# A change to a kernel

A Trainium2 kernel in Tile. Each change is traced through the code before it is run; then its result is given, and at the end why.

## The inputs

From the reference program:

~~~python
D_MODEL = 1024
BATCH = 1
SEQ = 512
DEPTH = 2
GRID_W = 64
CTX_LEN = 256
HEAD_DIM = 64
NORM_EPS = 1e-6
POOL_WIDTH = D_MODEL // 4
POOL_WINDOWS = (2, 4, 8, 16)
POOL_GROUP = POOL_WIDTH // 4
GLA_WIDTH = D_MODEL // 4
GLA_DK = 64
GLA_DV = 64
GLA_HEADS = GLA_WIDTH // GLA_DV
GLA_GATE_RANK = 16
GLA_GATE_NORM = 16.0
GLA_CHUNK = 64
ATTN_WIDTH = D_MODEL // 2
ATTN_Q_HEADS = ATTN_WIDTH // HEAD_DIM
ATTN_KV_HEADS = ATTN_Q_HEADS // 4
ATTN_KV_WIDTH = ATTN_KV_HEADS * HEAD_DIM
Q_BLOCK = 128
ROPE_THETA = 10000.0
MLP_HIDDEN = 4 * D_MODEL
IN_SIZES = (POOL_WIDTH,
            GLA_HEADS * GLA_DK, GLA_HEADS * GLA_DK,
            GLA_WIDTH, GLA_WIDTH,
            GLA_GATE_RANK, GLA_GATE_RANK,
            ATTN_WIDTH, ATTN_KV_WIDTH, ATTN_KV_WIDTH)
IN_WIDTH = sum(IN_SIZES)
MIX_WIDTH = POOL_WIDTH + GLA_WIDTH + ATTN_WIDTH
kernel_name = "hybrid_pool_gla_gqa_prefix_dit"
_drawn_inputs = setup_inputs
def setup_inputs(seed: int = 0) -> dict:
    key = jax.random.key(seed)
    ks = jax.random.split(key, 20)
    D = D_MODEL
    nrm = lambda k, shape, scale: jax.random.normal(k, shape, jnp.float32) * scale
    return {
        "x": nrm(ks[0], (BATCH, SEQ, D), 1.0),
        "c": nrm(ks[1], (BATCH, D), 1.0),
        "ctx": nrm(ks[2], (BATCH, CTX_LEN, D), 1.0),
        "c_ctx": nrm(ks[3], (D,), 1.0),
        "w_mod": nrm(ks[4], (DEPTH, D, 6 * D), 0.5 * D ** -0.5),
        "b_mod": nrm(ks[5], (DEPTH, 6 * D), 0.01),
        "g_mix": 1.0 + nrm(ks[6], (DEPTH, D), 0.05),
        "w_in": nrm(ks[7], (DEPTH, D, IN_WIDTH), D ** -0.5),
        "w_pool": nrm(ks[8], (DEPTH, 4, POOL_GROUP, POOL_GROUP), POOL_GROUP ** -0.5),
        "s_pool": 1.0 + nrm(ks[9], (DEPTH, POOL_WIDTH), 0.1),
        "w_gate": nrm(ks[10], (DEPTH, 2, GLA_GATE_RANK, GLA_HEADS * GLA_DK), GLA_GATE_RANK ** -0.5),
        "b_gate": nrm(ks[11], (DEPTH, 2, GLA_HEADS * GLA_DK), 0.1),
        "g_gla": 1.0 + nrm(ks[12], (DEPTH, GLA_DV), 0.05),
        "g_q": 1.0 + nrm(ks[13], (DEPTH, HEAD_DIM), 0.05),
        "g_k": 1.0 + nrm(ks[14], (DEPTH, HEAD_DIM), 0.05),
        "w_out": nrm(ks[15], (DEPTH, MIX_WIDTH, D), MIX_WIDTH ** -0.5),
        "g_mlp": 1.0 + nrm(ks[16], (DEPTH, D), 0.05),
        "w_up": nrm(ks[17], (DEPTH, D, MLP_HIDDEN), D ** -0.5),
        "w_down": nrm(ks[18], (DEPTH, MLP_HIDDEN, D), MLP_HIDDEN ** -0.5),
        "g_final": 1.0 + nrm(ks[19], (D,), 0.05),
    }
def setup_inputs(seed=0):
    import zlib
    import numpy as np
    out = dict(_drawn_inputs(seed))
    spreads = {}
    factors = {'ctx': 2.845,
     'g_mix': 3.336,
     's_pool': 3.017,
     'b_gate': 8.0,
     'g_gla': 8.0,
     'g_q': 8.0,
     'g_k': 8.0,
     'g_mlp': 3.409}
    for name, (base, spread) in spreads.items():
        noise = np.random.default_rng([zlib.crc32(name.encode()), seed]).standard_normal(out[name].shape)
        drawn = base * np.exp(spread * noise) if base else spread * noise
        out[name] = __import__('jax').numpy.asarray(drawn.astype(out[name].dtype))
    for name, factor in factors.items():
        out[name] = (out[name] * factor).astype(out[name].dtype)
    return out
~~~

## The kernel

This version passes the check below. Parts that the changes do not touch are left out, as marked.

~~~python
from contextlib import ExitStack
import numpy as np
import concourse.bass as bass
import concourse.tile as tile
from concourse import mybir
from concourse.masks import make_identity
from concourse._compat import with_exitstack
F32 = mybir.dt.float32
F32R = mybir.dt.float32r
I32 = mybir.dt.int32
AF = mybir.ActivationFunctionType
ALU = mybir.AluOpType
AX = mybir.AxisListType
D = 1024
NL = 512
NC = 256
NT = NL + NC
# ... lines 18 to 25 stand in the diff
         "tttgggtttgttggttttgtttgt")
@with_exitstack
def hybrid_kernel(ctx, tc, x, c, cx, c_ctx, w_mod, b_mod, g_mix, w_in, w_pool, s_pool, w_gate, b_gate,
                  g_gla, g_q, g_k, w_out, g_mlp, w_up, w_down, g_final, k_mask, k_rope, k_edge, k_invw, out):
    nc = tc.nc
    V, A, G, T = nc.vector, nc.scalar, nc.gpsimd, nc.tensor
# ... lines 32 to 38 stand in the diff
    pb = ctx.enter_context(tc.tile_pool(name="pb", bufs=3, space=bass.MemoryType.PSUM))
    pc = ctx.enter_context(tc.tile_pool(name="pc", bufs=1, space=bass.MemoryType.PSUM))
    uid = [0]
    def nm(s):
        uid[0] += 1
# ... lines 44 to 49 stand in the diff
        return pb.tile([128, 512], F32, tag="pb", name=nm(s))
    def psC(s):
        return pc.tile([128, 512], F32, tag="pc", name=nm(s))
    def sub_lo(lo, full, hi):
        V.tensor_tensor(lo, full, hi.bitcast(F32), ALU.subtract)
    A.preload_act_table_set("natural_log_exp_and_others")
    crow = slot("crow", w=128)[0:32]
# ... lines 57 to 67 left out
    one = const.tile([128, 1], F32, name="one")
# ... lines 69 to 75 left out
    def silu(dst, src, tmp):
        V.tensor_scalar(tmp, src, -87.0, None, ALU.max)
        A.activation(tmp, tmp, AF.Exp, scale=-1.0)
        A.activation(tmp, tmp, AF.Ln, bias=one)
        A.activation(tmp, tmp, AF.Exp, scale=-1.0)
        V.tensor_tensor(dst, src, tmp, ALU.mult)
# ... lines 82 to 84 left out
    T.transpose(pcv[:, 0:32], crow, ident[0:32, 0:32])
# ... lines 86 to 89 left out
    V.tensor_tensor(sel.rearrange("p (v s) -> p v s", v=2), iv[:, 0:2, 0:2], iv[:, 2:4, 0:2], ALU.add)
# ... lines 91 to 97 left out
    def load_params(l):
        prow = slot("prow", w=128)[0:NV]
# ... lines 100 to 103 left out
        nc.scalar.dma_start(prow[22:23, 0:64], g_gla[l].unsqueeze(0))
        nc.scalar.dma_start(prow[22:23, 64:128], g_gla[l].unsqueeze(0))
        pv = psB("pv")
        T.transpose(pv[:, 0:NV], prow, ident[0:NV, 0:NV])
        V.tensor_copy(vec[:, l * NV:(l + 1) * NV], pv[:, 0:NV])
    def wload(*srcs, sl=False):
# ... lines 110 to 117 left out
        if sl:
            hi, lo = slot("whi", F32R, w=n), slot("wlo", F32R, w=n)
# ... lines 120 to 122 left out
        A.activation(hi, raw, AF.Copy)
        sub_lo(lo, raw, hi)
        return hi.rearrange("p (a b) -> p a b", b=shp[2]), lo.rearrange("p (a b) -> p a b", b=shp[2])
    def wcols(w, c0, n, ksplit, *more, sl=False):
        parts = []
        step = KT // ksplit
        for s in range(ksplit):
            parts.append(wload(*(w[s * step * 128:(s + 1) * step * 128, a:a + m].rearrange("(k p) n -> p k n", p=128)
                                 for a, m in ((c0, n),) + more), sl=sl))
        return lambda k: (parts[k // step][0][:, k % step], parts[k // step][1][:, k % step])
# ... lines 133 to 136 left out
    xD = dp.tile([NL, D], F32, name="xD")
    def modulation_round(l, r, modT):
        pm = psC("pm")
        for k in range(KT):
            yield
            for h in range(2):
# ... lines 143 to 145 left out
                for j in (2 * h, 2 * h + 1):
                    T.matmul(pm[32 * j:32 * j + 32, :], sstat[:, k, :], raw[:, (j % 2) * 512:(j % 2) * 512 + 512],
                             start=(k == 0), stop=(k == KT - 1), skip_group_check=True)
        mod_end(l, r, modT, pm)
    def mod_end(l, r, modT, pm):
# ... lines 151 to 154 left out
        V.tensor_tensor(brow, pm, brow, ALU.add)
        pt = psC("pt")
        for cc in range(4):
            T.transpose(pt[:, cc * 128:(cc + 1) * 128], brow[:, cc * 128:(cc + 1) * 128], ident)
# ... lines 159 to 165 left out
    def modulation_sums(l, r, modT, streams):
        pm = None
        for h in range(2):
            acc = [bp.tile([128, 1024], F32, tag="xn", name=nm("macc"), bufs=2) for _ in range(streams)]
            c0 = r * 2048 + h * 1024
            for k in range(KT):
# ... lines 172 to 175 left out
                for s in range(streams):
                    c_ = sstat[:, k, s:s + 1]
                    if k == 0:
                        A.activation(acc[s], raw, AF.Copy, scale=c_)
                    else:
                        V.scalar_tensor_tensor(acc[s], raw, c_, acc[s], ALU.mult, ALU.add)
            if pm is None:
                pm = psC("pm")
            for s in range(streams):
                for j in (2 * h, 2 * h + 1):
                    T.matmul(pm[32 * j:32 * j + 32, :], osel[:, s], acc[s][:, (j % 2) * 512:(j % 2) * 512 + 512],
                             start=(s == 0), stop=(s == streams - 1), skip_group_check=True)
        mod_end(l, r, modT, pm)
    def mod_vec(modT, idx, s):
        r, j0 = idx // 2, (idx % 2) * 2
        return modT[:, r, j0:j0 + 2, :, s]
# ... lines 192 to 203 left out
        A.activation(r, ss, AF.Ln, scale=1.0 / n, bias=epsc)
        A.activation(r, r, AF.Exp, scale=-0.5)
# ... lines 206 to 215 left out
        A.activation(xn, xt, AF.Square, accum_out=ss)
# ... lines 217 to 248 left out
    def fm_matmul(ps, wk, hT, nk, lat, ctxs, k0=0, k1=None):
        for k in range(k0, k1 or nk):
            wh, wl = wk(k)
            hh, hl = hT[k]
# ... lines 253 to 263 left out
    def tm_matmul(ps, t, wk, hT, nk, c0=0, n=None, k0=0, k1=None):
        for k in range(k0, k1 or nk):
            wh, wl = wk(k)
            hh, hl = hT[k]
# ... lines 268 to 271 left out
    def layer_tables(l, ta):
        L = {}
        mask = ta.tile([128, 5, 32], I32, name=nm("mask"))
# ... lines 275 to 286 left out
        for g in range(4):
            hh = 64 * (g % 2)
# ... lines 289 to 293 left out
        for i, dst in ((0, rq), (1, rk)):
            g_ = gr[:, i]
# ... lines 296 to 302 left out
        L.update(mask=mask, wg=wg, wpl=wpl, gr=gr, rq=rq, rk=rk)
# ... lines 304 to 308 left out
    def fin_scale(l, M, which):
        modT, scT, shT = M
        o = l * NV + 8 * which
        g_ = vec[:, o:o + 8].rearrange("p (j c) -> p j c", j=2)
# ... lines 313 to 338 left out
    for l in range(2):
        both = l == 0
# ... lines 341 to 343 left out
        N_ = NT if both else NL
# ... lines 345 to 348 left out
        if l == 0:
            xstack = ExitStack()
            bp = xstack.enter_context(tc.tile_pool(name="np", bufs=1))
            xT = [slot("xT") for _ in range(KT)]
            wm = w_mod[0, :, 0:2 * D].rearrange("(kk q p) (v h n) -> h kk q p v n", q=2, p=128, v=2, h=4)
            rawm = {}
            xin = {}
            def load_mod(h, kks=range(4)):
                for kk in kks:
                    rawm[h, kk] = bp.tile([128, 2, 2, 256], F32, tag="rawm", name=nm("rawm"), bufs=6)
                    for q in range(2):
                        nc.sync.dma_start(rawm[h, kk][:, q], wm[h, kk, q])
# ... lines 361 to 364 left out
            def mod_mm(h, kks=range(4)):
                if h not in pms:
                    pms[h] = psC("pm")
                for kk in kks:
                    for q in range(2):
                        for v in range(2):
                            g = 2 * q + v
                            T.matmul(pms[h][32 * g:32 * g + 32, 0:256], sstat[:, 2 * kk + q, :], rawm[h, kk][:, q, v],
                                     start=(kk == 0), stop=(kk == 3), skip_group_check=True)
            def mod_fin(h):
                brow = lay.tile([128, 512], F32, tag="brow", name=nm("brow"))[:, 0:256]
                A.activation(brow, pms[h][:, 0:256], AF.Copy)
                pt = psC("pt")
                for cc in range(2):
                    T.matmul(pt[:, cc * 4:(cc + 1) * 4], brow[:, cc * 128:(cc + 1) * 128], sel, start=True, stop=True)
                src = pt[:, 0:8].rearrange("p (c v s) -> p v c s", c=2, v=2)
                cs = slice(2 * h, 2 * h + 2)
                dst = [modT[:, 0, 2 * v + h // 2, 2 * (h % 2):2 * (h % 2) + 2, :] for v in range(2)]
                for v in range(2):
                    bias = cvec[:, 16 + 8 * v + 2 * h:18 + 8 * v + 2 * h]
                    V.tensor_tensor(dst[v], src[:, v], bias.unsqueeze(2).to_broadcast([128, 2, 2]), ALU.add)
                V.scalar_tensor_tensor(scT[:, 0, :, cs], dst[1].rearrange("p c s -> p s c"), 1.0,
                                       vec[:, cs].unsqueeze(1).to_broadcast([128, 2, 2]), ALU.add, ALU.mult)
                V.tensor_copy(shT[:, 0, :, cs], dst[0].rearrange("p c s -> p s c"))
            def scale_x(k, s):
                c0, c1 = (NL, NT) if s else (0, NL)
# ... lines 391 to 393 left out
                f = slot("f", w=c1 - c0)
                A.activation(hi[:, c0:c1], x_, AF.Identity, scale=sc_, bias=sh_)
                if s:
                    A.activation(f, x_, AF.Identity, scale=sc_, bias=sh_)
                else:
                    V.tensor_scalar(f, x_, sc_, sh_, ALU.mult, ALU.add)
                V.tensor_tensor(lo[:, c0:c1], f, hi[:, c0:c1].bitcast(F32), ALU.subtract)
# ... lines 401 to 404 left out
            def x_trans(t0, xns):
                for k2 in range(0, KT, 2):
                    ps = psB("ptr")
                    for kk in range(2):
                        for i, xn in enumerate(xns):
                            T.transpose(ps[:, kk * 256 + i * 128:kk * 256 + (i + 1) * 128],
                                        xn[:, (k2 + kk) * 128:(k2 + kk + 1) * 128], ident)
                    for kk in range(2):
                        dst = xT[k2 + kk][:, t0 * 128:t0 * 128 + 256]
                        if kk == 0:
                            A.activation(dst, ps[:, 0:256], AF.Copy)
                        else:
                            V.tensor_copy(dst, ps[:, 256:512])
# ... lines 418 to 480 left out
        mods = mod_rest(0, MODS[0]) if both else iter(())
        tstack = ExitStack()
        LT = layer_tables(l, tstack.enter_context(tc.tile_pool(name=f"ta{l}", bufs=1)))
        spoolT, bgT, gglaT, wg, wpl, gr, rq, rk, mask = (
            LT[n] for n in ("spoolT", "bgT", "gglaT", "wg", "wpl", "gr", "rq", "rk", "mask"))
        W = w_in[l]
        gstack = ExitStack()
        gp = gstack.enter_context(tc.tile_pool(name=f"gp{l}", bufs=1))
# ... lines 489 to 504 stand in the diff
        else:
            wk, wk1 = next_w
            ps, ps1 = psA("fm"), psA("fm")
            for p2 in range(2):
                fm_pair(ps, wk, hT, KT, p2)
# ... lines 510 to 513 left out
        wk = wkg if both else wcols(W, C_GV, 256, 4, (C_R, 32))
        for t in alltiles:
            if both and t < 3:
                ps = earlyt[t]
            else:
                ps = psB("tm")
                tm_matmul(ps[:, 0:288], t, wk, hT, KT)
            A.activation(GU[:, t], ps[:, 0:288], AF.Copy)
# ... lines 522 to 528 stand in the diff
        A.activation(rT, ps[0:32, 0:NT], AF.Copy)
        if l == 1:
            qk_proj(1, 0)
            qk_proj(1, 1)
        if l == 0:
            load_params(1)
            nc.scalar.dma_start(edge, k_edge)
            nc.scalar.dma_start(invw, k_invw)
        gate = [None, None]
        def gate_proj(pr):
            wk = wcols(W, C_GG + pr * 128, 128, 1)
# ... lines 540 to 546 stand in the diff
            V.tensor_scalar(tmp, gx, -87.0, None, ALU.max)
            A.activation(tmp, tmp, AF.Exp, scale=-1.0)
            A.activation(tmp, tmp, AF.Ln, bias=one)
            A.activation(tmp, tmp, AF.Exp, scale=-1.0)
            V.scalar_tensor_tensor(gx, tmp, gglaT, gx, ALU.mult, ALU.mult)
# ... lines 552 to 600 stand in the diff
                        T.transpose(ps[:, t * 128:(t + 1) * 128], kb[:, t * 128:(t + 1) * 128], ident)
                    A.activation(kbT, ps[:, 0:NT], AF.Copy)
                    order = [4, 5, 0, 1, 2, 3] if d == 0 else [5, 4, 3, 2, 1, 0]
                    st = gp.tile([128, 5, 64], F32, tag="st", name=nm("st"), bufs=3)
                    ps = psB("inc")
                    for i in range(5):
                        cc = order[i]
                        for hh in range(2):
                            T.matmul(ps[64 * hh:64 * hh + 64, i * 64:(i + 1) * 64],
                                     kbT[:, cc * 128 + 64 * hh:cc * 128 + 64 * hh + 64],
                                     GU[:, cc, pr * 128 + 64 * hh:pr * 128 + 64 * hh + 64], start=True, stop=True)
                    for i in range(5):
                        cc = order[i]
                        inc = ps[:, i * 64:(i + 1) * 64]
                        if i == 0:
                            V.tensor_copy(st[:, 0], inc)
# ... lines 617 to 693 stand in the diff
                    ds = [d for d in range(2) if (d, cc) in S0[pr]]
                    for hh in range(2):
                        rows = slice(64 * hh, 64 * hh + 64)
                        T.matmul(ps[rows, cs], GU[:, cc, pr * 128 + hh * 64:pr * 128 + hh * 64 + 64], AT[hh][:, cc],
                                 start=True, stop=not ds, skip_group_check=True)
                    for d in ds:
                        for hh in range(2):
                            rows = slice(64 * hh, 64 * hh + 64)
# ... lines 702 to 710 stand in the diff
                for cc in range(ncl):
                    T.matmul(pss[:, 2 * cc:2 * cc + 2], o2[:, cc * 128:(cc + 1) * 128], blk, start=True, stop=True)
                ss = mp.tile([128, 2 * ncl], F32, tag="ssg", name=nm("ssg"))
                V.tensor_copy(ss, pss[:, 0:2 * ncl])
                r = rstd_of(ss, 64, "rsg")
                ogl = slot("ogl")
                for c0, cn in ((0, 4), (4, 2)):
                    if c0 >= ncl:
                        continue
                    prb = psB("rg")
                    for ci in range(cn):
                        for hh in range(2):
                            T.matmul(prb[64 * hh:64 * hh + 64, ci * 128:(ci + 1) * 128],
                                     r[:, 2 * (c0 + ci) + hh:2 * (c0 + ci) + hh + 1].to_broadcast([128, 64]), ident,
                                     start=True, stop=True)
                    cs = slice(c0 * 128, (c0 + cn) * 128)
                    A.activation(ogl[:, cs], prb[:, 0:cn * 128], AF.Copy)
                    V.tensor_tensor(ogl[:, cs], ps[:, cs], ogl[:, cs], ALU.mult)
                G.tensor_tensor(ogl[:, 0:NA], ogl[:, 0:NA], gate[pr][:, 0:NA], ALU.mult)
# ... lines 730 to 736 stand in the diff
        UKt = []
        pmt = [None, None]
        def qview(t, hp):
            c0 = (t % 3) * 256 + (hp % 2) * 128
            return Uq[hp // 2][t // 3][:, c0:c0 + 128]
        def vview(t, kv):
            return UVt[0][:, t * 128 + kv * 64:t * 128 + kv * 64 + 64]
        def rope_mult(v, tab, tmp, nt, nh):
            for half in range(2):
                for z in range(2):
                    d0 = half * 32 + z * 16
                    s0 = half * 32 + (1 - z) * 16
                    G.tensor_tensor(tmp[:, :, :, d0:d0 + 16], v[:, :, :, s0:s0 + 16],
                                    tab[:, 1, :, d0:d0 + 16].unsqueeze(2).to_broadcast([128, nt, nh, 16]), ALU.mult)
            V.tensor_tensor(v, v, tab[:, 0].unsqueeze(2).to_broadcast([128, nt, nh, 64]), ALU.mult)
            V.tensor_tensor(v, v, tmp, ALU.add)
        def head_norm(v, sq, nh, post=None):
            A.activation(sq, v, AF.Square)
            ss = mp.tile([128, nh], F32, tag="ssa", name=nm("ssa"))
            V.tensor_reduce(ss, sq, AX.X, ALU.add)
            r = rstd_of(ss, 64, "rsa", post)
            V.tensor_tensor(v, v, r.unsqueeze(2).to_broadcast([128, nh, 64]), ALU.mult)
        def k_proj():
            wk = wcols(W, C_AQ + 512, 256, 2)
            UK = slot("UK")
            UKt.append(UK)
            UV = slot("UV")
            UVt.append(UV)
            for t in alltiles:
                ps = psB("tm")
                tm_matmul(ps[:, 0:256], t, wk, hT, KT)
# ... lines 768 to 774 stand in the diff
                      sq[:, 0:NL].rearrange("p (t h e) -> p t h e", h=2, e=64), 4, 2)
            kc = UK[:, NL:NT].rearrange("p (m e) -> p m e", e=64)
            V.tensor_tensor(kc, kc, gr[:, 1].unsqueeze(1).to_broadcast([128, 4, 64]), ALU.mult)
            yield
        def q_proj(cb):
            wk = wcols(W, C_AQ + cb * 256, 256, 2)
            for t in live:
                g = t // 3
                if t % 3 == 0:
                    Uq[cb][g] = slot("Uq")
                uq = Uq[cb][g]
                ps = psB("tm")
                tm_matmul(ps[:, 0:256], t, wk, hT, KT)
                A.activation(uq[:, (t % 3) * 256:(t % 3) * 256 + 256], ps[:, 0:256], AF.Copy)
# ... lines 789 to 795 stand in the diff
                    nr = nt if g == 0 else 1
                    u4 = uv_.rearrange("p (t h e) -> p t h e", h=4, e=64)
                    s4 = sq.rearrange("p (t h e) -> p t h e", h=4, e=64)
                    rope_mult(u4[:, 0:nr], rq[:, :, 3 * g:3 * g + nr], s4[:, 0:nr], nr, 4)
                    if nr < nt:
                        qc = uq[:, nr * 256:nt * 256].rearrange("p (m e) -> p m e", e=64)
                        V.tensor_tensor(qc, qc, gr[:, 0].unsqueeze(1).to_broadcast([128, (nt - nr) * 4, 64]), ALU.mult)
                    yield
        def p_proj(bp_):
            wk = wcols(W, bp_ * 128, 128, 1)
            ps = psA("fm")
            fm_matmul(ps, wk, hT, KT, True, both)
            m_ = slot("pm")
            A.activation(m_[:, 0:N_], ps[:, 0:N_], AF.Copy)
# ... lines 810 to 815 left out
        def mix_new(k):
            mixT[k] = (slot("mixh", F32R), slot("mixl", F32R))
            return mixT[k]
        def pool_thread():
            for bp_ in range(2):
                m_ = pmt[bp_]
                for d0, cn in (((0, NL), (NL, NC)) if both else ((0, NL),)):
                    w_ = cn + 16
                    pt, sa, sb = [slot("pl", w=w_) for _ in range(3)]
                    G.memset(pt[:, 0:8], 0.0)
                    G.memset(pt[:, 8 + cn:w_], 0.0)
                    G.tensor_copy(pt[:, 8:8 + cn], m_[:, d0:d0 + cn])
                    V.tensor_tensor(sa[:, 1:w_ - 1], pt[:, 0:w_ - 2], pt[:, 1:w_ - 1], ALU.add)
                    if bp_ == 0:
                        V.tensor_tensor(sb[64:128, 2:w_ - 2], sa[64:128, 1:w_ - 3], sa[64:128, 3:w_ - 1], ALU.add)
                    else:
                        V.tensor_tensor(sb[:, 2:w_ - 2], sa[:, 1:w_ - 3], sa[:, 3:w_ - 1], ALU.add)
                        V.tensor_tensor(sa[:, 4:w_ - 4], sb[:, 2:w_ - 6], sb[:, 6:w_ - 2], ALU.add)
                        V.tensor_tensor(sb[64:128, 8:w_ - 8], sa[64:128, 4:w_ - 12], sa[64:128, 12:w_ - 4], ALU.add)
                    for rows, s_ in ((slice(0, 64), sa), (slice(64, 128), sb)):
                        G.tensor_tensor(s_[rows, 8:16], s_[rows, 8:16], edge[rows, bp_, 0], ALU.mult)
                        G.tensor_tensor(s_[rows, cn:cn + 8], s_[rows, cn:cn + 8], edge[rows, bp_, 1], ALU.mult)
                        V.scalar_tensor_tensor(m_[rows, d0:d0 + cn], s_[rows, 8:8 + cn], invw[rows, bp_:bp_ + 1],
                                               pt[rows, 8:8 + cn], ALU.mult, ALU.subtract)
# ... lines 840 to 842 left out
                T.matmul(ps[:, 0:NL], wpl[:, bp_], m_[:, 0:NL], start=True, stop=True)
                if both:
                    T.matmul(ps[:, NL:NT], wpl[:, bp_], m_[:, NL:NT], start=True, stop=True)
                V.tensor_scalar(m_[:, 0:N_], ps[:, 0:N_], spoolT[:, bp_:bp_ + 1], None, ALU.mult)
                A.activation(hi[:, 0:N_], m_[:, 0:N_], AF.Copy)
                G.tensor_tensor(lo[:, 0:N_], m_[:, 0:N_], hi[:, 0:N_].bitcast(F32), ALU.subtract)
                yield
        kst = []
        def k_stack():
            ps = psA("kT")
            for t in alltiles:
                T.transpose(ps[:, t * 128:(t + 1) * 128], UKt[0][:, t * 128:(t + 1) * 128], ident)
            for kv in range(2):
                kh, kl = slot("kh", F32R), slot("kl", F32R)
                src = ps[64 * kv:64 * kv + 64, 0:NT]
                A.activation(kh[0:64], src, AF.Copy)
                sub_lo(kl[0:64], src, kh[0:64])
                A.activation(kh[64:128], src, AF.Copy)
                G.tensor_copy(kl[64:128], kl[0:64].bitcast(F32))
                kst.append((kh, kl))
        nunits = 0
        def ptiles(n):
            tag = "lo" if n % 2 else "hi"
            return [wp.tile([128, 1024], F32, tag=tag, name=nm("p"))[:, 0:NT] for _ in range(4)]
        def softmax_part(n, hp, q0, P):
            kh, kl = kst[hp // 2]
            sm = mp.tile([128, 4], F32, tag="sm", name=nm("sm"), bufs=4)
            nmx = mp.tile([128, 4], F32, tag="nmx", name=nm("nmx"), bufs=4)
            if q0 == 4:
                sc_ = psA("scc")
                for i in range(4):
                    lq = qst[2 * hp + i // 2][:, NL + (i % 2) * 128:NL + (i % 2) * 128 + 128]
                    sv = sc_[:, i * NC:(i + 1) * NC]
                    T.matmul(sv, lq, kh[:, NL:NT], start=True, stop=False)
                    T.matmul(sv, lq, kl[:, NL:NT], start=False, stop=True)
                V.tensor_reduce(nmx, sc_.rearrange("p (t k) -> p t k", t=4), AX.X, ALU.max, negate=True)
                yield
                pts = [t_[:, j * NC:(j + 1) * NC] for t_ in (slot("pcx", w=2 * NC), slot("pcx", w=2 * NC)) for j in range(2)]
                for i in range(4):
                    A.activation(pts[i], sc_[:, i * NC:(i + 1) * NC], AF.Exp, bias=nmx[:, i:i + 1], accum_out=sm[:, i:i + 1])
            else:
                pts = ptiles(n)
                for i in range(4):
# ... lines 886 to 888 left out
                    for z0, zn in ((0, NL), (NL, NC)):
                        T.matmul(sc_[:, z0:z0 + zn], lq, kh[:, z0:z0 + zn], start=True, stop=False)
                        T.matmul(sc_[:, z0:z0 + zn], lq, kl[:, z0:z0 + zn], start=False, stop=True)
                    sv = sc_[:, 0:NT]
                    V.tensor_reduce(nmx[:, i:i + 1], sv, AX.X, ALU.max, negate=True)
                    A.activation(pts[i], sv, AF.Exp, bias=nmx[:, i:i + 1], accum_out=sm[:, i:i + 1])
# ... lines 895 to 898 left out
        def value_part(n, hp, q0, P):
# ... lines 900 to 903 left out
            for ki, kt in enumerate(kts):
                pt_ = psB("pT")
                for i, p_ in enumerate(pts):
                    T.transpose(pt_[:, i * 128:(i + 1) * 128], p_[:, ki * 128:(ki + 1) * 128], ident)
                pe = slot("pe", w=512) if nunits - 1 - n < 1 else wp.tile([128, 1024], F32, tag="raw", name=nm("pe"),
                                                                          bufs=3)[:, 0:512]
                if ki % 3 < 2:
                    A.activation(pe, pt_, AF.Copy)
# ... lines 912 to 914 left out
                for hh in range(2):
                    T.matmul(av_[64 * hh:64 * hh + 64, 0:256], vst, pe[:, hh * 256:hh * 256 + 256],
# ... lines 917 to 919 left out
            for i in range(2):
                for hh in range(2):
                    T.matmul(rb_[64 * hh:64 * hh + 64, i * 128:(i + 1) * 128],
                             sm[:, 2 * hh + i:2 * hh + i + 1].to_broadcast([128, 64]), ident, start=True, stop=True)
            f = slot("f", w=512)
            rb = f[:, 256:512]
            A.activation(rb, rb_[:, 0:256], AF.Copy)
            f = f[:, 0:256]
            V.tensor_tensor(f, av_[:, 0:256], rb, ALU.mult)
            ms = slice(q0 * 128, q0 * 128 + 256)
            A.activation(mhi[:, ms], f, AF.Copy)
            G.tensor_tensor(mlo[:, ms], f, mhi[:, ms].bitcast(F32), ALU.subtract)
# ... lines 932 to 934 left out
        def q_stack(hp):
            mix_new(4 + hp)
            pq = [psB("qT"), psB("qT")] if both else [psB("qT")]
            for t in live:
                T.transpose(pq[t // 4][:, (t % 4) * 128:(t % 4 + 1) * 128], qview(t, hp), ident)
            for hh in range(2):
                qs = slot("qs", F32R)
                for i, pq_ in enumerate(pq):
                    n0, n1 = (0, NL) if i == 0 else (NL, NT)
                    src = pq_[64 * hh:64 * hh + 64, 0:n1 - n0]
                    A.activation(qs[0:64, n0:n1], src, AF.Copy)
                    sub_lo(qs[64:128, n0:n1], src, qs[0:64, n0:n1])
                qst[hp * 2 + hh] = qs
        def att_thread():
# ... lines 949 to 953 left out
            units = [(hp, q0) for hp in range(4) for q0 in ((0, 2, 4) if both else (0, 2))]
            nunits = len(units)
            prev = iter(())
            for n, (hp, q0) in enumerate(units):
                P = []
                for i, _ in enumerate(softmax_part(n, hp, q0, P)):
                    for _ in range(2 if i < 2 else 1):
                        next(prev, None)
                    yield
                run(prev)
                if q0 == 0 and hp < 3:
                    q_stack(hp + 1)
                prev = value_part(n, hp, q0, P)
                next(pool_, None)
                yield
            yield from prev
# ... lines 970 to 984 left out
        bp = xstack.enter_context(tc.tile_pool(name=f"bp{l}", bufs=1))
# ... lines 986 to 992 left out
        ga = [load_ga(l, 0, s) for s in range(2 if both else 1)]
# ... lines 994 to 996 left out
        def out_res(cb, p2, ps):
            sl = slice(cb * 256, (cb + 1) * 256)
            tmp = bp.tile([128, 512], F32, tag="rtmp", name=nm("rtmp"), bufs=2)
            t3 = tmp.rearrange("p (t d) -> p t d", t=2)
            V.tensor_tensor(t3, ps.rearrange("p (t d) -> p t d", t=2),
                            ga[0 if p2 < 2 else 1][:, sl].unsqueeze(1).to_broadcast([128, 2, 256]), ALU.mult)
            (V if cb >= 2 else G).tensor_tensor(XP[p2][:, :, sl], XP[p2][:, :, sl], t3, ALU.add)
# ... lines 1004 to 1022 left out
        ga = [load_ga(l, 1, s) for s in range(2 if both else 1)]
        NB = HID // 512
        pend = None
        def down(act, b, after=None):
            wd = [wrows(w_down[l], b * 512 + i * 128) for i in range(4)]
            def res(t, hf, ps):
                tmp = bp.tile([128, 512], F32, tag="rtmp", name=nm("rtmp"), bufs=2)
                sl = slice(hf * 512, (hf + 1) * 512)
                V.tensor_tensor(tmp, ps, ga[0 if t < 4 else 1][:, sl], ALU.mult)
                (V if b == NB - 1 and not both and t == 3 else G).tensor_tensor(X[t][:, sl], X[t][:, sl], tmp, ALU.add)
            for t in live:
                if b < NB - 1 or not both:
# ... lines 1035 to 1047 left out
        if both:
            MODS[1] = mod_tiles(1)
            mods = mod_all(1, MODS[1])
        for b in range(NB):
            act = []
            for i in range(4):
                nj = 2 if both else 4
# ... lines 1055 to 1064 left out
                                fm_pair(pss[j], wks[j], h2, KT, p2)
                    ps = pss[i]
                else:
                    wk = wcols(w_up[l], b * 512 + i * 128, 128, 1)
                    ps = psA("up")
# ... lines 1070 to 1076 stand in the diff
                act.append((ah, al))
                next(mods, None)
            if pend is not None:
                down(*pend)
            pend = (act, b)
        run(mods)
        if both:
# ... lines 1084 to 1090 left out
        else:
            gf = bp.tile([128, D], F32, tag="ga", name="gf", bufs=2)
            nc.scalar.dma_start(gf, g_final.partition_broadcast(128))
            halves = [slice(0, 512), slice(512, 1024)]
            def after(t):
                y0, y1 = slot("y", w=512), slot("y", w=512)
                ss = mp.tile([128, 2], F32, tag="ssf", name=nm("ssf"))
                sq = bp.tile([128, 512], F32, tag="full", name=nm("sqf"), bufs=2)
                c0, c1 = halves
                for h, cs in enumerate(halves):
                    A.activation(sq, X[t][:, cs], AF.Square, accum_out=ss[:, h:h + 1])
                G.tensor_tensor(y0, X[t][:, c0], gf[:, c0], ALU.mult)
                G.tensor_tensor(ss[:, 0:1], ss[:, 0:1], ss[:, 1:2], ALU.add)
                r = rstd_of(ss[:, 0:1], D, "rstd")
                A.activation(y0, y0, AF.Copy, scale=r)
                nc.scalar.dma_start(out[0, t * 128:(t + 1) * 128, c0], y0)
                V.scalar_tensor_tensor(y1, X[t][:, c1], r, gf[:, c1], ALU.mult, ALU.mult)
                nc.sync.dma_start(out[0, t * 128:(t + 1) * 128, c1], y1)
            down(*pend, after)
    xstack.close()
def _constants():
# ... lines 1112 to 1120 stand in the diff
    rope = np.zeros((2, NL, 64), f)
    for half, pos in enumerate((tok // 64, tok % 64)):
        ang = (pos.astype(f)[:, None] * inv).astype(f)
        cs, sn = np.cos(ang).astype(f), np.sin(ang).astype(f)
        o = half * 32
# ... lines 1126 to 1132 left out
    for g, w in enumerate((2, 4, 8, 16)):
        rows = slice(64 * (g % 2), 64 * (g % 2) + 64)
        invw[rows, g // 2] = 1.0 / w
# ... lines 1136 to 1138 left out
        edge[rows, g // 2, 0] = (w / cnt[:8]).astype(f)
        edge[rows, g // 2, 1] = (w / cnt[-8:]).astype(f)
    return {"k_mask": mask, "k_rope": rope, "k_edge": edge, "k_invw": invw}
_INS = ["x", "c", "ctx", "c_ctx", "w_mod", "b_mod", "g_mix", "w_in", "w_pool", "s_pool", "w_gate", "b_gate",
        "g_gla", "g_q", "g_k", "w_out", "g_mlp", "w_up", "w_down", "g_final"]
def kernel(**inputs):
# ... lines 1145 to 1150 left out
    for name, a in host.items():
        arrays[f"in_{name}_dram"] = a
        args.append(nc.dram_tensor(f"in_{name}_dram", a.shape, mybir.dt.from_np(a.dtype), kind="ExternalInput").ap())
    args.append(nc.dram_tensor("out_dram", (1, NL, D), F32, kind="ExternalOutput").ap())
# ... lines 1155 to 1158 left out
~~~

## The check

Each version is built for the chip and then run in the instruction-level simulator with its race detector on. The run must end, and the outputs must be finite and agree with the reference within bounds. A version can fail by a data race, a semaphore race, a deadlock, NaN or inf, wrong values, a read of memory that it has not written, or a refusal by the build. The simulator fills memory that was never written with NaN and refuses most reads of bytes that still belong to an earlier tile. Tile gives a tile its slot at its first write; tiles of one tag take their slots in the order in which the code first writes them, while other ready work may be reordered; a deadlock over slots is found when the kernel is built. The race detector takes semaphore waits and drains, with what follows from them, as order. Queue order serves between TensorE's matmuls and transposes, except in the row-tile case below; on another engine it does not order a compute instruction's write after an earlier compute instruction's read, whatever the distance. It also counts as data races, when nothing orders them, two engines on one PSUM bank and 32-partition quadrant, reads included; two matmuls from different row tiles of one tiling mode into one bank and quadrant; and two Pool instructions in which different Q7 cores both read or both write the same 16 partitions, the cores being counted from each operand's start partition. A wait on an engine's compute instruction covers its earlier compute instructions. Most reads of SBUF or PSUM bytes last written under another tensor's name are refused, padding included.

## Change 1, to the kernel above

~~~diff
--- before.py
+++ after.py
@@ -18,8 +18,9 @@
 KT = 8
 HID = 4096
 EPS = 1e-6
-LEVELS = (64, 32, 16, 8, 4, 2, 1)
+LEVELS = (1, 2, 4, 8, 16, 32, 64)
 C_GV, C_GG, C_R, C_AQ = 768, 1024, 1280, 1312
+GT = 5
 STEPS = ("aggaamgmagagaaagaaaamgaaaaamagaaaagaaaaaagmgaaaagamggmggmgtt"
          "mggtttmtttgttgtmgtggtttgtttgttmgtmtgttmgtt",
          "ggggagaggaaagaaggaaaaaagaaaagaaaggaagaaggatatgatttttgaatgttg"
@@ -32,7 +33,7 @@
     const = ctx.enter_context(tc.tile_pool(name="const", bufs=1))
     lay = ctx.enter_context(tc.tile_pool(name="lay", bufs=1))
     wp = ctx.enter_context(tc.tile_pool(name="wp", bufs=5))
-    sp = ctx.enter_context(tc.tile_pool(name="sp", bufs=33))
+    sp = ctx.enter_context(tc.tile_pool(name="sp", bufs=29))
     mp = ctx.enter_context(tc.tile_pool(name="mp", bufs=2))
     dp = ctx.enter_context(tc.tile_pool(name="dp", bufs=1, space=bass.MemoryType.DRAM))
     pa = ctx.enter_context(tc.tile_pool(name="pa", bufs=2, space=bass.MemoryType.PSUM))
@@ -44,6 +45,11 @@
         return f"{s}_{uid[0]}"
     def slot(s, dt=F32, w=NT):
         return sp.tile([128, w], dt, tag="S", name=nm(s))
+    def wide(s, dt=F32):
+        return sp.tile([128, 2 * NT + 32], dt, tag="W", name=nm(s), bufs=2)
+    def by_parity(t, s):
+        return t[:, 0:2 * (NT + s)].rearrange("p (u r) -> p u r", u=2)[:, :, 0:NT].rearrange(
+            "p u (n v) -> p n u v", v=2 * s)[:, :, :, 0:s]
     def psA(s):
         return pa.tile([128, 1024], F32, tag="pa", name=nm(s))
     def psB(s):
@@ -489,16 +495,19 @@
         GU = gp.tile([128, 6, 288], F32, tag="GU", name=nm("GU"))
         def gslot(s, tag, dt=F32, bufs=1, w=NT):
             return gp.tile([128, w], dt, tag=tag, name=nm(s), bufs=bufs)
-        gq, gk = [None, None], [None, None]
+        gq, KK = [None, None], [None, None]
         def qk_proj(pr, qk, ps=None):
             isk = qk == 1
             if ps is None:
                 ps = psA("fm")
                 fm_matmul(ps, wcols(W, 256 + qk * 256 + pr * 128, 128, 1), hT, KT, True, both or isk)
-            dst = slot("gk" if isk else "gq")
-            n = NT if (both or isk) else NL
-            A.activation(dst[:, 0:n], ps[:, 0:n], AF.Copy, scale=(1.0 if isk else 0.125))
-            (gk if isk else gq)[pr] = dst
+            if isk:
+                KK[pr] = wide("KK")
+                A.activation(KK[pr][:, 0:NT], ps[:, 0:NT], AF.Copy)
+                G.tensor_copy(KK[pr][:, NT:2 * NT], KK[pr][:, 0:NT])
+            else:
+                gq[pr] = slot("gq")
+                A.activation(gq[pr][:, 0:N_], ps[:, 0:N_], AF.Copy, scale=0.125)
         if both:
             qk_proj(0, 0, early[0])
             qk_proj(0, 1, early[1])
@@ -522,7 +531,7 @@
         if l == 0:
             qk_proj(1, 0)
             qk_proj(1, 1)
-        rT = gp.tile([32, NT], F32, tag="gt", name=nm("rT"), bufs=7)
+        rT = gp.tile([32, NT], F32, tag="gt", name=nm("rT"), bufs=GT)
         ps = psA("rT")
         for t in alltiles:
             T.transpose(ps[0:32, t * 128:(t + 1) * 128], GU[:, t, 256:288], ident)
@@ -540,7 +549,7 @@
             ps = psA("fm")
             fm_matmul(ps, wk, hT, KT, True, both)
             g_ = slot("gate")
-            gx, tmp = g_[:, 0:N_], gslot("sg", "gt", bufs=7)[:, 0:N_]
+            gx, tmp = g_[:, 0:N_], gslot("sg", "gt", bufs=GT)[:, 0:N_]
             A.activation(gx, ps[:, 0:N_], AF.Copy)
             gate[pr] = g_
             yield
@@ -552,49 +561,38 @@
         def gla_thread():
             ncl = 6 if both else 4
             NA = ncl * 128
-            BS = []
-            scanm = gslot("scanm", "gt", bufs=7, w=NT + 1)
-            G.memset(scanm, 1.0)
-            G.memset(scanm[:, 0:NT + 1:128], 0.0)
-            for pr in range(2):
-                bs = []
+            GS, QQ, S0, ATS = [None, None], [None, None], [{}, {}], [None, None]
+            def decay(pr):
+                GS[pr] = []
                 for d in range(2):
                     yield
                     ps = psA("z")
                     lw = wg[:, d, pr * 128:(pr + 1) * 128]
                     T.matmul(ps[:, 0:NL], lw, rT[:, 0:NL], start=True, stop=True)
                     T.matmul(ps[:, NL:NT], lw, rT[:, NL:NT], start=True, stop=True)
-                    z = gslot("z", "gt", bufs=7)
-                    e = gslot("e", "gt", bufs=7)
+                    z = slot("z")
+                    e = gslot("e", "gt", bufs=GT)
                     A.activation(z, ps[:, 0:NT], AF.Identity, bias=bgT[:, 2 * d + pr:2 * d + pr + 1])
                     V.scalar_tensor_tensor(e, z, -1.0, z, ALU.mult, ALU.max)
                     A.activation(e, e, AF.Exp, scale=-1.0)
                     A.activation(e, e, AF.Ln, bias=one)
                     V.scalar_tensor_tensor(z, z, 0.0, e, ALU.min, ALU.subtract)
-                    b_ = slot("b")
-                    if d == 0:
-                        V.tensor_tensor_scan(b_, scanm[:, 0:NT], z, 0.0, ALU.mult, ALU.add)
-                    else:
-                        V.tensor_tensor_scan(b_[:, ::-1], scanm[:, 1:NT + 1][:, ::-1], z[:, ::-1], 0.0, ALU.mult, ALU.add)
-                    bs.append(b_)
-                BS.append(bs)
-            S0 = [{}, {}]
-            ATS = [None, None]
+                    A.activation(z, z, AF.Exp, scale=1.0 / 16)
+                    gs = {1: z}
+                    tree = slot("tree")
+                    o = 0
+                    for s in LEVELS:
+                        n = NT // (2 * s)
+                        prev = gs[s].rearrange("p (n u) -> p n u", u=2)
+                        gs[2 * s] = tree[:, o:o + n]
+                        G.tensor_tensor(gs[2 * s], prev[:, :, 0], prev[:, :, 1], ALU.mult)
+                        o += n
+                    GS[pr].append(gs)
             def states(pr):
-                k_ = gk[pr]
                 for d in range(2):
                     yield
-                    b_ = BS[pr][d]
-                    b3 = b_.rearrange("p (c i) -> p c i", i=128)
-                    edgec = 127 if d == 0 else 0
-                    bl = b3[:, :, edgec:edgec + 1]
-                    ebl = mp.tile([128, 6], F32, tag="ebl", name=nm("ebl"))
-                    A.activation(ebl.unsqueeze(2), bl, AF.Exp, scale=1.0 / 16)
-                    kb = gslot("kb", "gt", bufs=7)
-                    kb3 = kb.rearrange("p (c i) -> p c i", i=128)
-                    V.tensor_tensor(kb3, bl.to_broadcast([128, 6, 128]), b3, ALU.subtract)
-                    A.activation(kb, kb, AF.Exp, scale=1.0 / 16)
-                    V.tensor_tensor(kb, kb, k_, ALU.mult)
+                    ebl = GS[pr][d][128]
+                    kb = KK[pr][:, d * NT:(d + 1) * NT]
                     kbT = slot("kbT")
                     ps = psA("kbt")
                     for t in range(6):
@@ -617,77 +615,74 @@
                         else:
                             V.scalar_tensor_tensor(st[:, i], st[:, i - 1], ebl[:, cc:cc + 1], inc, ALU.mult, ALU.add)
                         S0[pr][(d, order[i + 1])] = st[:, i]
+            def grow(x, odd, g, s, n0):
+                u = 1 if odd else 0
+                n = n0 // (2 * s)
+                x4 = x[:, 0:n0].rearrange("p (n u s) -> p n u s", u=2, s=s)[:, :, u]
+                g4 = g[s][:, 0:2 * n].rearrange("p (n u) -> p n u", u=2)[:, :, 1 - u:2 - u]
+                V.tensor_tensor(x4, x4, g4.to_broadcast([128, n, s]), ALU.mult)
             def levels(pr):
-                q_, k_ = gq[pr], gk[pr]
-                bF, bB = BS[pr]
+                q_, gF, gB = gq[pr], GS[pr][0], GS[pr][1]
+                kk = KK[pr]
+                qq = gp.tile([128, 2 * NT + 32], F32, tag="QQ", name=nm("QQ"))
+                QQ[pr] = qq
+                kF, kB, qB, qF = kk[:, 0:NT], kk[:, NT:2 * NT], qq[:, 0:NT], qq[:, NT:2 * NT]
                 at = gp.tile([128, 2, ncl, 128], F32, tag="AT", name=nm("AT"))
                 AT = [at[:, 0], at[:, 1]]
                 ATS[pr] = AT
                 dg = gp.tile([128, 2, ncl, 32], F32, tag="dg", name=nm("dg"))
                 for li in range(8):
                     yield
-                    if li < 7:
-                        s = LEVELS[li]
-                        n = NA // (2 * s)
-                        xq = gslot("xq", "gt", bufs=7)
-                        bF4 = bF[:, 0:NA].rearrange("p (n u s) -> p n u s", u=2, s=s)
-                        bB4 = bB[:, 0:NA].rearrange("p (n u s) -> p n u s", u=2, s=s)
-                        xq4 = xq[:, 0:NA].rearrange("p (n u s) -> p n u s", u=2, s=s)
-                        refF = bF4[:, :, 0, s - 1:s].to_broadcast([128, n, s])
-                        refB = bB4[:, :, 1, 0:1].to_broadcast([128, n, s])
-                        eq = V if l == 0 and pr == 0 and li in (3, 4) else G
-                        eq.tensor_tensor(xq4[:, :, 1], bF4[:, :, 1], refF, ALU.subtract)
-                        eq.tensor_tensor(xq4[:, :, 0], bB4[:, :, 0], refB, ALU.subtract)
-                        A.activation(xq[:, 0:NA], xq[:, 0:NA], AF.Exp, scale=1.0 / 16)
-                        V.tensor_tensor(xq[:, 0:NA], xq[:, 0:NA], q_[:, 0:NA], ALU.mult)
-                        if s > 1:
-                            xk = gslot("xk", "gt", bufs=7)
-                            xk4 = xk[:, 0:NA].rearrange("p (n u s) -> p n u s", u=2, s=s)
-                            G.tensor_tensor(xk4[:, :, 0], refF, bF4[:, :, 0], ALU.subtract)
-                            G.tensor_tensor(xk4[:, :, 1], refB, bB4[:, :, 1], ALU.subtract)
-                            A.activation(xk[:, 0:NA], xk[:, 0:NA], AF.Exp, scale=1.0 / 16)
-                            ek = G if pr == 0 and li == (4, 1)[l] else V
-                            ek.tensor_tensor(xk[:, 0:NA], xk[:, 0:NA], k_[:, 0:NA], ALU.mult)
-                        else:
-                            xk = k_
-                    else:
-                        xq, xk = q_, k_
-                    bw = 64 if li == 0 else 32
+                    s = LEVELS[li - 1] if li else 0
+                    bw = max(s, 32)
                     nb = 128 // bw
                     ps = psA("att")
+                    if 0 < s < 32:
+                        ks, qs_ = by_parity(kk, s), by_parity(qq, s)
                     for c in range(ncl):
                         for g in range(nb):
                             j0 = c * 128 + g * bw
-                            i0 = c * 128 + ((g ^ 1) if li < 2 else g) * bw
+                            i0 = c * 128 + (g ^ 1) * bw
+                            m = slice(j0 // (2 * s), (j0 + bw) // (2 * s)) if s else None
                             for hh in range(2):
                                 rows = slice(64 * hh, 64 * hh + 64)
                                 o0 = hh * 512 + c * bw
-                                T.matmul(ps[g * bw:(g + 1) * bw, o0:o0 + bw], xk[rows, j0:j0 + bw], xq[rows, i0:i0 + bw],
-                                         start=True, stop=True)
+                                if s == 0:
+                                    a_, b_ = kF[rows, j0:j0 + bw], q_[rows, j0:j0 + bw]
+                                elif s < 32:
+                                    a_, b_ = ks[rows, m], qs_[rows, m]
+                                else:
+                                    a_, b_ = (kB if g % 2 else kF)[rows, j0:j0 + bw], (qB if g % 2 else qF)[rows, i0:i0 + bw]
+                                T.matmul(ps[g * bw:(g + 1) * bw, o0:o0 + bw], a_, b_, start=True, stop=True)
+                    if s == 0:
+                        V.tensor_tensor(qF[:, 0:NA], q_[:, 0:NA], gF[1][:, 0:NA], ALU.mult)
+                        V.tensor_tensor(qB[:, 0:NA], q_[:, 0:NA], gB[1][:, 0:NA], ALU.mult)
+                    else:
+                        grow(qF, True, gF, s, NA)
+                        grow(kF, False, gF, s, NT)
+                        grow(qB, False, gB, s, NA)
+                        grow(kB, True, gB, s, NT)
                     pv_ = ps.rearrange("p (h c i) -> p h c i", h=2, i=bw)[:, :, 0:ncl]
-                    if li < 2:
+                    if s >= 32:
                         for g in range(nb):
                             for hh in range(2):
                                 A.activation(AT[hh][g * bw:(g + 1) * bw, :, (g ^ 1) * bw:((g ^ 1) + 1) * bw],
                                              pv_[g * bw:(g + 1) * bw, hh], AF.Copy)
-                    elif li == 2:
+                    elif s == 0:
                         A.activation(dg, pv_, AF.Copy)
                     else:
-                        mk = mask[:, li - 3].unsqueeze(1).to_broadcast([128, ncl, 32])
+                        mk = mask[:, li - 1].unsqueeze(1).to_broadcast([128, ncl, 32])
                         for hh in range(2):
                             V.copy_predicated(dg[:, hh], mk, pv_[:, hh])
-                for g in range(4):
-                    for hh in range(2):
-                        A.activation(AT[hh][32 * g:32 * g + 32, :, 32 * g:32 * g + 32], dg[32 * g:32 * g + 32, hh], AF.Copy)
+                    if s == 16:
+                        for g in range(4):
+                            for hh in range(2):
+                                A.activation(AT[hh][32 * g:32 * g + 32, :, 32 * g:32 * g + 32],
+                                             dg[32 * g:32 * g + 32, hh], AF.Copy)
             def outputs(pr):
                 yield
-                q_, bs, AT = gq[pr], BS[pr], ATS[pr]
-                qe = []
-                for d in range(2):
-                    t_ = gslot("qe", "gt", bufs=7)
-                    A.activation(t_[:, 0:NA], bs[d][:, 0:NA], AF.Exp, scale=1.0 / 16)
-                    V.tensor_tensor(t_[:, 0:NA], t_[:, 0:NA], q_[:, 0:NA], ALU.mult)
-                    qe.append(t_)
+                AT = ATS[pr]
+                qe = [QQ[pr][:, (1 - d) * NT:(2 - d) * NT] for d in range(2)]
                 ps = psA("o")
                 for cc in range(ncl):
                     cs = slice(cc * 128, (cc + 1) * 128)
@@ -702,9 +697,9 @@
                             T.matmul(ps[rows, cs], S0[pr][(d, cc)][rows], qe[d][rows, cs], start=False, stop=d == ds[-1],
                                      skip_group_check=True)
                 yield
-                o2 = gslot("o2", "gt", bufs=7)
+                o2 = gslot("o2", "gt", bufs=GT)
                 A.activation(o2[:, 0:NA], ps[:, 0:NA], AF.Square)
-                osb = gslot("osb", "gt", bufs=7)
+                osb = gslot("osb", "gt", bufs=GT)
                 V.tensor_copy(osb[:, 0:NA], ps[:, 0:NA])
                 ps = osb
                 pss = psB("ss")
@@ -730,7 +725,8 @@
                 hi, lo = mix_new(2 + pr)
                 A.activation(hi[:, 0:NA], ogl[:, 0:NA], AF.Copy)
                 G.tensor_tensor(lo[:, 0:NA], ogl[:, 0:NA], hi[:, 0:NA].bitcast(F32), ALU.subtract)
-            for step, pr in ((states, 0), (levels, 0), (states, 1), (outputs, 0), (levels, 1), (outputs, 1)):
+            for step, pr in ((decay, 0), (levels, 0), (states, 0), (decay, 1), (outputs, 0), (levels, 1), (states, 1),
+                             (outputs, 1)):
                 yield from step(pr)
         Uq = [[None, None], [None, None]]
         UVt = []
@@ -768,7 +764,7 @@
                 A.activation(UK[:, t * 128:(t + 1) * 128], ps[:, 0:128], AF.Copy)
                 A.activation(UV[:, t * 128:(t + 1) * 128], ps[:, 128:256], AF.Copy)
                 yield
-            sq = gslot("sq", "gt", bufs=7)
+            sq = gslot("sq", "gt", bufs=GT)
             head_norm(UK.rearrange("p (m e) -> p m e", e=64), sq.rearrange("p (m e) -> p m e", e=64), 12)
             yield
             rope_mult(UK[:, 0:NL].rearrange("p (t h e) -> p t h e", h=2, e=64), rk,
@@ -789,7 +785,7 @@
                 yield
                 if t % 3 == 2 or t == live[-1]:
                     nt = t % 3 + 1
-                    sq = gslot("sq", "gt", bufs=7)[:, 0:nt * 256]
+                    sq = gslot("sq", "gt", bufs=GT)[:, 0:nt * 256]
                     uv_ = uq[:, 0:nt * 256]
                     head_norm(uv_.rearrange("p (m e) -> p m e", e=64), sq.rearrange("p (m e) -> p m e", e=64), nt * 4, 0.125)
                     yield
@@ -1070,7 +1066,11 @@
                     fm_matmul(ps, wk, h2, KT, True, both)
                 r_ = slot("relu")
                 A.activation(r_[:, 0:N_], ps[:, 0:N_], AF.Relu)
-                ah, al = slot("ah", F32R), slot("al", F32R)
+                if b % 2 and i < 2:
+                    w_ = wide("a", F32R)
+                    ah, al = w_[:, 0:NT], w_[:, NT:2 * NT]
+                else:
+                    ah, al = slot("ah", F32R), slot("al", F32R)
                 V.tensor_tensor(r_[:, 0:N_], r_[:, 0:N_], r_[:, 0:N_], ALU.mult)
                 A.activation(ah[:, 0:N_], r_[:, 0:N_], AF.Copy)
                 sub_lo(al[:, 0:N_], r_[:, 0:N_], ah[:, 0:N_])
@@ -1112,9 +1112,8 @@
     j = np.arange(128)[:, None]
     i = 32 * (j // 32) + np.arange(32)[None, :]
     mask = np.zeros((128, 5, 32), np.int32)
-    for n, s in enumerate(LEVELS[3:]):
+    for n, s in enumerate(LEVELS[:5]):
         mask[:, n] = (j // (2 * s) == i // (2 * s)) & (j // s != i // s)
-    mask[:, 4] = j == i
     f = np.float32
     inv = np.power(f(10000.0), -np.arange(0, 32, 2, dtype=f) / f(32.0)).astype(f)
     tok = np.arange(NL)
~~~

### Trace

1. The hunks in order.
- `LEVELS` is reversed to (1..64) and `GT = 5` is added.
- The `sp` pool goes from 33 to 29 buffers. `wide` adds tag "W" (two tiles of 1568 columns), and `by_parity` is a strided view.
- `qk_proj` writes keys twice into `KK` (W). `gk` is gone.
- Tag "gt" goes from 7 to 5 buffers.
- The scans and `scanm` give way to `decay`: `z` and `tree` in S, products on Pool.
- `states` reads `KK` and the tree; `ebl` and `kb` tiles are gone.
- `levels` grows `kk` and `qq` in place, and QQ is a new gp tag.
- `outputs` reads QQ, and the step order changes.
- In the MLP, odd `b` with `i < 2` uses `wide`.
- The masks come from `LEVELS[:5]`; the diagonal mask is dropped.

2. Does the tree fit? The outputs of `n = NT // (2 * s)` are 384, 192, 96, 48, 24, 12 and 6, in all 762 of 768 columns. At s = 1 `prev` is z as 384 pairs; at s = 64 it is 12 values, giving `gs[128]` six columns. Each slice is written before the next trip reads it. All operands start at partition 0, so each Q7 core keeps its own partitions, and nothing touches PSUM. `ebl[:, cc:cc+1]` with cc up to 5 lies inside the six columns.

3. Is the algebra the old one? Old forward query factor: exp((bF_i − refF)/16), the product of g from the start of the odd half to i inclusive. New: `qF = q_*gF[1]` at li 0, so at s = 1 an odd i holds q·g_i, as needed. `grow(qF, True, ...)` has u = 1 and multiplies odd blocks by `1 - u` = 0, the even sibling's product. At s = 2 that gives the product from the block's start. Forward key: the product over j+1 to the end of the even half. At s = 1 this is empty and kF = k; then even blocks are multiplied by the odd sibling. Backward: qB runs from i to the end of the even half, and even blocks take the odd sibling. kB runs from the odd half's start to j−1, and odd blocks take the even sibling. All four agree.

4. After s = 64, kF is exp(bl − b) for d = 0 and kB is the product before j for d = 1, matching the old `kb`. `kb = KK[pr][:, d * NT:(d + 1) * NT]` picks kF, then kB. `qe` for d = 0 is QQ[NT:2NT] = qF, and for d = 1 qB. The order (levels, 0) then (states, 0) then (outputs, 0) makes the grown values complete before they are read.

5. `by_parity` with s = 16: r = 784, and u = 1 starts at 784 = NT + 16, the first odd block of the second half. The last read is 784 + 23·32 + 15 = 1535, inside 2·NT = 1536. With s = 1, u = 1 starts at 769 and the last element is 769 + 766 = 1535. So even j reads kF and odd j reads kB, in natural column order; qq gives qB for even i and qF for odd i. The 32 padding columns are sliced over but no element of them is addressed. In layer 1 the qq halves are written for 512 columns and the highest block read ends at 511 of each half.

6. Is a four-dimensional matmul operand legal? `ks[rows, m]` is [64, 32/(2s), 2, s]: partition plus three free dims, 32 elements. The SBUF page of the Trainium skill gives a 4-D tensor layout with later dims as steps along the partition, and the steps here stay inside the tile. Whether the builder compares the [32, 32] output with a split free shape is not shown; the element counts agree.

7. Row tiles and banks: hh picks rows 0–63 or 64–127, and `o0 = hh*512 + ...` puts each in its own 2 KiB bank. At bw = 64, 6·64 = 384 columns; at 32, 192. No bank is shared by two row tiles.

8. Is `dg` complete? li = 0 has s = 0 and copies all of k·q, right on the diagonal. li 1 to 5 use `mask[:, li - 1]`, which are s = 1, 2, 4, 8, 16 and match `LEVELS[:5]`. Every off-diagonal pair in a 32 block differs at exactly one of these levels, so each is overwritten once. At s = 16 the copy to AT comes after the predicated copies. li 6 and 7 fill the 32 and 64 blocks with `g ^ 1`. Dropping the diagonal mask costs nothing.

9. In-place `grow`: V reads and writes the same x4 elements, with the gate as the other input. Both start in quadrant 0, so the two-quadrant hang does not apply. The matmuls earlier in the same trip read kk and qq; Tile adds the wait for that write-after-read. At s = 1, g4 is [128, 384, 1] and broadcasts to itself; in layer 1 at s = 64 the query grows have n = 4 and 8 gate columns.

10. Slots of the single-buffer tags: QQ, AT and dg of pair 1 are first written in (levels, 1), after (outputs, 0) has read pair 0's. `st` has 3 buffers; states(1) comes after outputs(0) released two. Tag "gt" holds rT until decay(1), one sg or sq, one e, or o2 with osb: five at most.

11. Tag W: KK[0] and KK[1] fill both buffers, KK[0] until states(0) and KK[1] until states(1). In the MLP b = 1 takes both; `down(*pend)` for b = 1 comes at the end of trip b = 2, before trip 3 writes its own. The b = 7 pair needs its `down` before layer 1's KK; that line is in the omitted part.

12. Tag S in the MLP: h2 is taken as eight hi/lo pairs, 16. One act has 8 and the odd one 4, with one relu: 29, exactly the pool. The old count was 16 + 16 + 1 = 33, also exact.

13. Tag S in GLA: old held gq 2, gk 2, b 4 = 8. New holds gq 2, z 2, tree 2 at first; gq[0] is last read at li 0, and z at the s = 1 grow, leaving gq[1] and two trees = 3. That is five fewer for four buffers removed. With `STEPS` unchanged the yields stay 28 (2+8+2+2+2+8+2+2). For pair 1, z and tree make 5 in all beside the projections. In the attention stretch trees and a gate leave 3 where 5 stood; a count there (kst 4, qst 4, six mix pairs, UV, Uq 2, pcx 2, f) reaches 29. In layer 1 a program-order count at outputs(0) can exceed 29 while hT is live, but the later projection matmuls that free hT need weight and PSUM buffers, not S, and may run ahead. The thread order is left out, so this remains a doubt, not a cycle.

14. Space: S loses 12288 bytes, W adds 12544, gt loses 6368, QQ adds 6272, and `ebl` goes. Growth is about a hundred bytes; the total cannot be formed.

15. Values: z is at most 0 before the Exp, so gates lie in (0, 1] and products can only underflow toward zero. No division or positive exponent appears. All 768 key columns are written in both layers: `qk_proj` copies NT columns, and for pair 1 `both or isk` covers the context.

16. Weighing: no certain fault was found. The riskiest new access is the parity view over `kk` and `qq`, closed by the `[:, :, :, 0:s]` slice ending at column 1535. Remaining risks are the exact S count (deadlock), then a shape check or space (refusal). The forecast is a pass.

Verdict before the run: it passes the check (chance of passing: 76 in 100).

### Result

The version was refused by the build.

~~~text
AssertionError: matmul: the stationary operand (lhsT) lowers to [[1568, 64], [2, 16], [769, 2]], which must be a [K, M] pattern with exactly one free dimension (got 3 dims including the partition dim); slice or rearrange lhsT so its free dims merge (the compiler back end: "RHS AP can only have one free dimension")
  line 1155, in kernel: hybrid_kernel(tc, *args)
  line 973, in hybrid_kernel: next(ths[ch], None)
  line 730, in gla_thread: yield from step(pr)
  line 656, in levels: T.matmul(ps[g * bw:(g + 1) * bw, o0:o0 + bw], a_, b_, start=True, stop=True)
~~~

## Trying a fix

The refused operand is `a_`, the stationary side of the `T.matmul` in `levels` at s = 1. `ks[rows, m]` takes 64 partitions of a 1568-column tile, then 16 pairs at step 2 and two halves at step 769 = NT + 1, with the one-element last dim gone. The two free dims do not merge, while lhsT may have only one. The line `ks, qs_ = by_parity(kk, s), by_parity(qq, s)` set it off; step 6 of the trace counted elements only. Levels 2 to 16 have the same slip. A repair must give each 32-column key block one step. Copying the parity view into a "gt" tile before the matmuls keeps the in-place growth. The query view, whose acceptance the message leaves open, is gathered likewise. Only NA columns are copied, since layer 1 leaves the rest of QQ unwritten.

~~~diff
--- before.py
+++ after.py
@@ -639,10 +639,12 @@
                     ps = psA("att")
                     if 0 < s < 32:
-                        ks, qs_ = by_parity(kk, s), by_parity(qq, s)
+                        ks, qs_ = gslot("xk", "gt", bufs=GT), gslot("xq", "gt", bufs=GT)
+                        for dst, src in ((ks, kk), (qs_, qq)):
+                            V.tensor_copy(dst[:, 0:NA].rearrange("p (n u v) -> p n u v", u=2, v=s),
+                                          by_parity(src, s)[:, 0:NA // (2 * s)])
                     for c in range(ncl):
                         for g in range(nb):
                             j0 = c * 128 + g * bw
                             i0 = c * 128 + (g ^ 1) * bw
-                            m = slice(j0 // (2 * s), (j0 + bw) // (2 * s)) if s else None
                             for hh in range(2):
                                 rows = slice(64 * hh, 64 * hh + 64)
@@ -651,5 +653,5 @@
                                     a_, b_ = kF[rows, j0:j0 + bw], q_[rows, j0:j0 + bw]
                                 elif s < 32:
-                                    a_, b_ = ks[rows, m], qs_[rows, m]
+                                    a_, b_ = ks[rows, j0:j0 + bw], qs_[rows, j0:j0 + bw]
                                 else:
                                     a_, b_ = (kB if g % 2 else kF)[rows, j0:j0 + bw], (qB if g % 2 else qF)[rows, i0:i0 + bw]
~~~

Both matmul operands become plain 32-column slices in natural order, the form that the kernel already used, and the gathers finish before `grow` changes their sources. The copies have three free dims, as `rope_mult` has. The "gt" pool keeps five buffers: rT, one sq and the two gathered tiles make four in program order. The build stopped at the first parity level, so a deadlock over tag S or a lack of space may still be hidden. Chance of passing: 66 in 100.

The patched version passed the check.

The run confirms that flat operands at s = 1 to 16 build and, in simulation only, not on a chip, give right values. The patch cures the fault and keeps the in-place growth, but gives up direct reads of the parity views for two "gt" tiles and two copies at each of these five levels. At s = 1 the key copy is redundant: `kF` still equals k. Whether the query copy was needed is not proven. The forecast's four "gt" tiles rest on an unprinted thread order.

## Why change 1 failed

The rule that decides the case is the one that the refusal states and quotes from the compiler back end: the stationary operand of a matmul is a partition dim and one free dim, so its columns must be reachable with one step. The earlier kernel was protected by its contiguous `xk[rows, j0:j0 + bw]`, a plain slice of a tile in natural column order.

On a chip. The build refuses this version, so no program exists and nothing reaches a chip.

The trace in hindsight. Step 6 went wrong. It asked the right question about `ks[rows, m]`, then answered it from the SBUF page's 4-D layout for operands in general and from the equal element counts. It took one rule for the stationary and moving operands alike, and its only doubt was whether a split shape compares with the output. Writing out the steps for s = 1, one within a half and one between halves, would have shown two dims that cannot merge, passed as the second argument of `T.matmul`. The TensorE page of the Trainium skill gives a hint: its constraints for the fast weight load give a column count and a single column step.

Step 16 named this view as the riskiest access, then closed it with column 1535, which settles bounds and not operand legality. The doubts of steps 13 and 14 over the slots of tag "S" and over space were no fault: the patched version has the same 29 buffers and the same pools, and it passes. Its gathered tiles also fit in the 5 buffers of "gt".

To carry over. When a change feeds `T.matmul` a strided or parity view, write the step and count of each free dim of the stationary operand and check that they merge into one; a general operand layout with several free dims is not evidence that the stationary operand may have them.
